# A change to a kernel

A Trainium2 kernel in raw Bass. Each change is traced through the code before it is run; then its result is given, and at the end why.

## The inputs

From the reference program:

~~~python
D_MODEL = 2048
BATCH = 1
SEQ = 256
DEPTH = 1
CHUNK = 64
MIX_WIDTH = D_MODEL
POOL_WIDTH = MIX_WIDTH // 2
POOL_WINDOWS = (2, 4, 8, 16)
POOL_GROUP = POOL_WIDTH // len(POOL_WINDOWS)
HGRN_WIDTH = MIX_WIDTH - POOL_WIDTH
HGRN_HEAD_DIM = 128
HGRN_HEADS = HGRN_WIDTH // HGRN_HEAD_DIM
IN_WIDTH = POOL_WIDTH + 4 * HGRN_WIDTH
D_FF = 4 * D_MODEL
EPS = 1e-6
GRID_W = 64
CTX_LEN = 256
N_MIXERS = 3
N_MOD = 6
NEG_INF = -1e30
D_FF_2 = 5632
FFN_CONV = 3
CHUNK_2 = 128
A_WIDTH = 2 * D_MODEL
A_GROUPS = 16
NA_HEADS = 16
NA_HEAD_DIM = D_MODEL // NA_HEADS
NA_KH_MAX = 8
NA_KW = 16
RNN_WIDTH = D_MODEL
RNN_HEADS = 16
RNN_HEAD_DIM = RNN_WIDTH // RNN_HEADS
RNN_CONV = 4
RG_C = 8.0
N_A_LAYERS = (DEPTH + N_MIXERS - 1) // N_MIXERS
N_B_LAYERS = (DEPTH + N_MIXERS - 2) // N_MIXERS
N_C_LAYERS = (DEPTH + N_MIXERS - 3) // N_MIXERS
_drawn_inputs = setup_inputs
def setup_inputs(seed=0):
    out = dict(first_inputs(seed))
    for name, value in second_inputs(seed + 1).items():
        if name != "x":
            out[name + "_2"] = value
    return out
def setup_inputs(seed=0):
    import zlib
    import numpy as np
    out = dict(_drawn_inputs(seed))
    spreads = {}
    factors = {'pool_b': 4.947,
     'ada_b_2': 2.673,
     'ffn_conv_b_2': 7.666,
     'a_g_v_2': 3.61,
     'a_b_s_2': 2.764}
    for name, (base, spread) in spreads.items():
        noise = np.random.default_rng([zlib.crc32(name.encode()), seed]).standard_normal(out[name].shape)
        drawn = base * np.exp(spread * noise) if base else spread * noise
        out[name] = jnp.asarray(drawn.astype(out[name].dtype))
    for name, factor in factors.items():
        out[name] = (out[name] * factor).astype(out[name].dtype)
    return out
~~~

## The kernel

This version passes the check below. Parts that the changes do not touch are left out, as marked.

~~~python
import concourse.bass as bass
from concourse import mybir
from contextlib import ExitStack, contextmanager
F32 = mybir.dt.float32
F32R = mybir.dt.float32r
I32 = mybir.dt.int32
ACT = mybir.ActivationFunctionType
ALU = mybir.AluOpType
AX = mybir.AxisListType
P = 128
T = 256
D = 2048
KT = D // P
NC = 512
MT = NC // P
UK = 2
UW = UK * NC
# ... lines 18 to 23 stand in the diff
HD = 128
POOLT = 8
WINDOWS = (2, 4, 8, 16)
PAD = 16
# ... lines 28 to 32 left out
G_OUT = 10
G_MLP = 14
G_AV = G_MLP + 32
G_AU = G_AV + 8
G_FF = G_AU + 16
# ... lines 38 to 41 left out
ADA_PER_GROUP = 4
ADA_GROUPS = 48
ADA_PER_VEC = 32
BY_POOL = (1, 3, 5, 6)
H_A, H_F = 16, 24
class Count:
    def __init__(self, sem):
        self.sem, self.done, self.off = sem, 0, 0
# ... lines 50 to 58 stand in the diff
def build(nc, xT, wstream, astream, cT, adab, gains, cwp, gvp, bsp, wsT, poolw, poolp, lbl, masks, corr, eye_in, out):
    ctx = ExitStack()
    with ctx:
        slab = ctx.enter_context(nc.sbuf_tensor("slab", [P, SPAN // 4], F32))
        base = nc.sbuf_base - SPAN
        at = [base]
        def region(size):
            o = at[0]
            at[0] += size
            assert at[0] <= base + SPAN, at[0] - base
            return o
        def place(name, offset, shape, dt=F32):
            return nc.alloc_sbuf_tensor_at(name, shape, dt, offset=offset)
        sem = lambda n: ctx.enter_context(nc.semaphore(n))
        KB = 1024
# ... lines 74 to 76 left out
        xs = place("xs", region(32 * KB), [P, KT, 2 * T], F32R)
# ... lines 78 to 83 left out
        o_vs = region(4 * KB)
        sqs = place("sqs", region(2 * KB), [P, 2 * T])
        t0 = place("t0", region(4 * KB), [P, 2, 2 * T])
        t1 = place("t1", region(4 * KB), [P, 2, 2 * T])
# ... lines 88 to 91 left out
        zt = place("zt", o_v, [P, MT, T])
        gt = place("gt", o_v + 4 * KB, [P, MT, T])
        acc = place("acc", o_out, [P, KT, T])
        aring = place("aring", o_ada, [P, 2, UW])
# ... lines 96 to 102 stand in the diff
        vv = place("vv", o_v + 16 * KB, [P, 2, HEADS * HD])
        oo = place("oo", o_v + 24 * KB, [P, HEADS, T])
        kk = place("kk", o_out, [P, 4 * T])
        bb = place("bb", o_out + 4 * KB, [P, 4 * T])
# ... lines 107 to 121 left out
        gain = place("gain", region(7 * 64), [P, 7, KT])
        cw = place("cw", region(2 * FF2T * 4 * 4), [P, 2 * FF2T, 4])
        gv = place("gv", region(128), [P, 32])
        ab = place("ab", region(6 * 64), [P, 6, KT])
        mod = place("mod", region(6 * 64), [P, 6, KT])
        sc_c = place("sc_c", region(64), [P, KT])
        geff = place("geff", region(64), [P, KT])
        asum = place("asum", region(64), [P, KT])
# ... lines 130 to 135 stand in the diff
        pp = place("pp", o_vs + 3 * KB, [P, 3, 8])
        lb2 = place("lb2", o_vs + 3 * KB + 96, [P, 2, 8])
        lbt = place("lbt", o_vs + 3 * KB + 160, [P, 8])
        oml = place("oml", o_vs + 3 * KB + 192, [P, 8])
        lbm = place("lbm", o_vs + 3 * KB + 224, [P, 8])
        cor = place("cor", o_vs + 3 * KB + 256, [P, 4, 16])
        cf = place("cf", o_vs + 3 * KB + 512, [P, KT])
        bank = [ctx.enter_context(nc.psum_tensor(f"bank{i}", [P, NC], F32)) for i in range(4)]
        mis = [ctx.enter_context(nc.psum_tensor(f"mis{i}", [P, NC], F32)) for i in range(4)]
        raw_arrived = [sem(f"raw_arrived{i}") for i in range(RING)]
# ... lines 146 to 161 left out
        sg_ready = sem("sg_ready")
        gate_ready = sem("gate_ready")
        ada_used = sem("ada_used")
        ada_sum = sem("ada_sum")
# ... lines 166 to 173 stand in the diff
        xs_lo = sem("xs_lo")
        mix_t = sem("mix_t")
        mix_hi = sem("mix_hi")
        mix_lo = sem("mix_lo")
# ... lines 178 to 202 left out
        x_sum = sem("x_sum")
# ... lines 204 to 218 left out
        def _(sp):
            def unit(n, slot):
                if not (isinstance(n, int) and n < RING):
                    sp.wait_ge(lo_ready, n - RING + 1)
                sp.dma_start(raw[:, slot, :], wstream[bass.ds(n, 1), :, :].rearrange("o p w -> p (o w)")
                             ).then_inc(raw_arrived[slot], 16)
            def ada(k, slot, wait=True):
                if wait:
# ... lines 227 to 237 stand in the diff
                sp.dma_start(dst[:], src).then_inc(par_arrived, 16)
            for i in range(RING):
                unit(i, i)
            for dst, src in ((pw, poolw), (pp, poolp), (lb2, lbl), (mk, masks), (cor, corr)):
                sp.dma_start(dst[:], src).then_inc(mix_arrived, 16)
# ... lines 243 to 256 stand in the diff
            for n in range(G_DT * GU + RING, UNITS):
                unit(n, n % RING)
            for i in range(4):
                sp.wait_ge(out_ready, i + 1)
                sp.dma_start(out[:, 4 * i:4 * i + 4, :], acc[:, 4 * i:4 * i + 4, :]).then_inc(out_sent, 16)
            sp.wait_ge(out_sent, 64)
        @block.tensor
        def _(pe):
            def feature_unit(src, kt0, n, slot, first, last, pb, wait=None):
                if wait is not None:
                    pe.wait_ge(*wait)
# ... lines 268 to 279 left out
            def token_unit(kt0, n, slot, first, last, pb, wait=None):
                if wait is not None:
                    pe.wait_ge(*wait)
# ... lines 283 to 293 left out
            def group(j, src, pb, n=None, wait=None, token=False, units=GU, s0=0, between=None):
                n = j * GU if n is None else n
                if not (isinstance(j, int) and j < 2):
                    pe.wait_ge(bank_free, j * 2 - 2)
                for u in range(units):
                    w = wait(u) if wait else None
                    if token:
                        token_unit(UK * u, n + u, (s0 + u) % RING, u == 0, u == units - 1, pb, w)
                    else:
# ... lines 303 to 316 stand in the diff
                        pe.wait_ge(ada_used, m * ADA_PER_VEC + ADA_PER_VEC)
                    if u in (5, 6):
                        for c in range(8 * (u - 5), 8 * (u - 4)):
                            mm = pe.transpose(mis[c // MT][:, (c % MT) * P:(c % MT + 1) * P],
                                              aacc[:, c * P:(c + 1) * P], eye[:, :])
                        mm.then_inc(ada_sum, 1)
# ... lines 323 to 385 left out
            for j in range(G_OUT):
# ... lines 387 to 397 left out
                group(j, xs, 2 * (j % 2), wait=xs0(0), token=j in (4, 5), between=between)
            for g in range(4):
# ... lines 400 to 402 left out
                group(G_OUT + g, hs, 2 * (g % 2), wait=lambda u: (mix_lo, u + 1), between=between)
            stats_of_sum(1)
            stats(2)
            with pe.Fori(0, 4) as q:
                with pe.Fori(0, 2) as p:
                    for a in range(2):
                        group(q * 8 + p * 2 + (G_MLP + a), xs, 2 * a, wait=xs0(1))
# ... lines 410 to 416 stand in the diff
                for a in range(2):
                    group(p * 2 + (G_AV + a), xs, 2 * a, wait=xs0(2), token=True)
            for a in range(2):
                group(G_AV + 6 + a, xs, 2 * a, wait=xs0(2), token=True, between=ada_reduce(4) if a else None)
# ... lines 421 to 431 left out
            for half in range(2):
                with pe.Fori(0, 2) as p:
                    for a in range(2):
                        group(p * 2 + (G_AU + 8 * half + a), xs, 2 * a, wait=xs0(2))
                        spatial(p * 2 + (4 * half + a))
                hid = lambda u: (hid_lo, 2 + 2 * (H_A + 4 * half + u // 2 + 1))
                with pe.Fori(0, 2 if half else 1) as p:
                    for a in range(2):
                        group(p * 2 + (G_AU + 8 * half + 4 + a), hs, 2 * a, wait=hid)
                if not half:
                    for a in range(2):
                        group(G_AU + 6 + a, hs, 2 * a, wait=hid, between=ada_reduce(5) if a else None)
            stats_of_sum(5)
            with pe.Fori(0, 2) as c:
                with pe.Fori(0, 4) as p:
                    for a in range(2):
                        group(c * 12 + p * 2 + (G_FF + a), xs, 2 * a, wait=xs0(3))
                with pe.Fori(0, 2) as p:
                    for a in range(2):
                        group(c * 12 + p * 2 + (G_FF + 8 + a), hs, 2 * a,
                              wait=lambda u: (hid_lo, c * 8 + (2 + 2 * (H_F + u // 2 + 1))))
            with pe.Fori(0, 3) as p:
                for a in range(2):
                    group(p * 2 + (G_FT + a), xs, 2 * a, wait=xs0(3))
            for g in range(4):
                group(G_DT + g, hs, 2 * (g % 2), n=G_DT * GU + g * DTU, units=DTU, s0=2 * (g % 2),
                      wait=lambda u: (hid_lo, 2 + 2 * (H_F + 8 + u // 2 + 1)))
            stats_of_sum(6)
        @block.scalar
        def _(act):
            step = Count(act_step)
            def link(ins):
                ins.then_inc(act_step, 1)
                step.done += 1
                act.wait_ge(act_step, step.value())
            def split(n, slot):
                act.wait_ge(raw_arrived[slot], rounds(n, slot))
                if not (isinstance(n, int) and n < RING):
                    act.wait_ge(unit_used, n - RING + 1)
# ... lines 471 to 483 stand in the diff
                    evac()
            def squares(s, src, first=0, last=8, ready=None):
                if last == 8:
                    link(act.activation(junk[:, :], one[:, :], ACT.Sqrt))
                for i in range(first, last):
                    if ready is not None:
                        act.wait_ge(*ready(i))
                    if 8 * s + i - 1 > 0:
# ... lines 492 to 502 stand in the diff
                        for m in range(2):
                            t = 2 * i + m
# ... lines 505 to 512 stand in the diff
                    act.activation(dst(b), bank[2 * (j % 2) + b][:, :], ACT.Copy).then_inc(bank_free, 1)
            def relu2(j, h, a, tile):
                act.wait_ge(unit_used, j * GU + GU)
                for b in range(2):
                    act.wait_ge(hid_lo, h * 2 + (b + 1))
                    act.activation(t0[:, b, :], bank[2 * a + b][:, :], ACT.Relu).then_inc(bank_free, 1)
                    act.wait_ge(bank_free, j * 2 + (b + 1))
                    link(act.activation(t1[:, b, :], t0[:, b, :], ACT.Square))
                    act.activation(hs[:, bass.ds(tile + 2 * b, 2), 0:T], t1[:, b, :], ACT.Copy).then_inc(hid_hi, 1)
            def gelu_v(j, g, a):
                act.wait_ge(unit_used, j * GU + GU)
                for b in range(2):
                    dst = vtok[:, b, bass.ds(g * NC, NC)]
                    act.activation(dst, bank[2 * a + b][:, :], ACT.Gelu_apprx_tanh).then_inc(bank_free, 1)
                    act.wait_ge(bank_free, j * 2 + (b + 1))
                    act.activation(t0[:, b, :], dst, ACT.Square, accum_out=ssv[:, b, bass.ds(g, 1)])
            def gelu_u(j, g, h, a, tile):
                act.wait_ge(unit_used, j * GU + GU)
                for b in range(2):
                    act.wait_ge(hid_lo, h * 2 + (b + 1))
                    act.activation(t0[:, b, :], bank[2 * a + b][:, :], ACT.Gelu_apprx_tanh).then_inc(bank_free, 1)
                for b in range(2):
                    act.wait_ge(prod_ready, g * 2 + (b + 1))
                    act.activation(hs[:, bass.ds(tile + 2 * b, 2), 0:T], t1[:, b, :], ACT.Copy).then_inc(hid_hi, 1)
            def conv(j, a, pair, off, h):
# ... lines 538 to 540 left out
                for b in range(2):
                    if off:
                        act.wait_ge(gate_ready, pair * 2 + (b + 1))
                    for m in range(2):
                        tile = pair * 4 + (off + 2 * b + m)
                        ins = act.activation(zt[:, 2 * b + m, :], bank[2 * a + b][:, m * T:(m + 1) * T], ACT.Identity,
                                             bias=cw[:, bass.ds(tile, 1), 3], scale=cw[:, bass.ds(tile, 1), 1])
                    ins.then_inc(zt_ready, 1)
            def gate(j, a, pair, h):
                conv(j, a, pair, 0, h)
                for b in range(2):
                    act.wait_ge(bank_free, j * 2 + (b + 1))
                    act.activation(gt[:, 2 * b:2 * b + 2, :], zt[:, 2 * b:2 * b + 2, :], ACT.Sigmoid
                                   ).then_inc(sg_ready, 1)
            def value(j, a, pair, h, tile):
                conv(j, a, pair, FF2T, h)
                for b in range(2):
                    act.wait_ge(prod_ready, pair * 2 + (b + 1 + 16))
                    act.activation(hs[:, bass.ds(tile + 2 * b, 2), 0:T], t1[:, b, :], ACT.Copy).then_inc(hid_hi, 1)
# ... lines 560 to 598 left out
            def root_heads(hf):
                h4 = slice(4 * hf, 4 * hf + 4)
                act.wait_ge(h_va, hf + 1)
                act.activation(sq8[:, h4, :], sq8[:, h4, :], ACT.Sqrt).then_inc(h_sd, 1)
            def mix_half(lo, hi):
                for i in range(lo, hi):
                    act.wait_ge(mix_t, i + 1)
                    src = mixf if i < 4 else oo
# ... lines 607 to 609 left out
            for j in range(G_OUT):
                def after(i, j=j):
# ... lines 612 to 635 left out
                def evac(j=j):
# ... lines 637 to 644 left out
            for g in range(4):
                def after(i, g=g):
# ... lines 647 to 652 left out
                def evac(j=G_OUT + g, g=g):
                    copy_out(lambda b: acc[:, 4 * g + 2 * b:4 * g + 2 * b + 2, :], j, j * GU)
                    group_squares(1, acc, j, g)
                body((G_OUT + g) * GU, evac, after=after)
# ... lines 657 to 668 stand in the diff
                        body(j * GU, lambda: group_squares(3, acc, j, g))
                else:
# ... lines 671 to 687 stand in the diff
            for half in range(2):
                with act.Fori(0, 2) as p:
                    for a in range(2):
                        j = p * 2 + (G_AU + 8 * half + a)
                        g = p * 2 + (4 * half + a)
                        body(j * GU, lambda: gelu_u(j, g, g + H_A, a, p * 8 + 4 * a))
                if half:
                    for g in range(4):
                        j = G_AU + 12 + g
                        body(j * GU, lambda: group_squares(5, x, j, g))
                else:
                    with act.Fori(0, 2) as p:
# ... lines 700 to 715 stand in the diff
                body((j + 1) * GU, lambda: value(j + 1, 1, p + 8, p + (H_F + 8), p * 4), late=True)
            for g in range(4):
                body(G_DT * GU + g * DTU, lambda: group_squares(6, x, G_DT + g, g), units=DTU, s0=2 * (g % 2))
            root(6)
        @block.gpsimd
        def _(pool):
# ... lines 722 to 731 left out
                    pool.tensor_copy(o[:, 1], v[:, :, 1, :]).then_inc(h_arg, 1)
                else:
                    pool.tensor_tensor(o[:, 1], v[:, :, 1, :], end, ALU.subtract).then_inc(h_arg, 1)
            for hf in range(2):
# ... lines 736 to 743 stand in the diff
                    else:
                        pool.wait_ge(sq_used, 8 * s + i)
                        pool.tensor_tensor(sqs[:, :], sqs[:, :], t0[:, i % 2, :], ALU.add).then_inc(sq_used, 1)
        @block.vector
        def _(dve):
            step = Count(dve_step)
            adas = Count(ada_used)
            def link(ins):
                ins.then_inc(dve_step, 1)
                step.done += 1
                dve.wait_ge(dve_step, step.value())
            def split(n, slot):
                dve.wait_ge(hi_ready, n + 1)
                dve.tensor_tensor(wlo[:, slot, :], raw[:, slot, :], whi[:, slot, :].bitcast(F32), ALU.subtract
                                  ).then_inc(lo_ready, 1)
            def ada(k, slot, kt, half):
                dve.wait_ge(ada_arrived[slot], (k - slot) * 8 + 16)
                a = aacc[:, half * UW:(half + 1) * UW]
# ... lines 762 to 768 stand in the diff
                    if i == units - 1 and not late:
# ... lines 770 to 805 stand in the diff
                        for t in range(2 * i, 2 * i + 2):
                            ins = dve.scalar_tensor_tensor(out=acc[:, t, :], in0=acc[:, t, :],
                                                           scalar=gain[:, g, t:t + 1], in1=rstd[:, :],
                                                           op0=ALU.mult, op1=ALU.mult)
                        ins.then_inc(term_ready, 1)
                    if i >= 1:
                        c = slice(2 * i - 2, 2 * i)
                        dve.wait_ge(term_ready, 8 * v + i)
                        dve.tensor_tensor(x[:, c, :], x[:, c, :], acc[:, c, :], ALU.add).then_inc(x_sum, 1)
            def make_xs(z, gn, shift=None, meanwhile=None):
                def normed(i):
                    if i >= 2:
                        dve.wait_ge(xs_lo, 8 * z + i - 1)
                    for m in range(2):
                        ins = dve.scalar_tensor_tensor(out=t1[:, i % 2, m * T:(m + 1) * T], in0=x[:, 2 * i + m, :],
                                                       scalar=gn[:, 2 * i + m:2 * i + m + 1], in1=rstd[:, :],
                                                       op0=ALU.mult, op1=ALU.mult)
                    ins.then_inc(nt_ready, 1)
                normed(0)
                for i in range(8):
                    if i < 7:
                        normed(i + 1)
                    dve.wait_ge(xs_hi, 8 * z + i + 1)
                    if shift is None:
                        dve.tensor_tensor(xs[:, 2 * i:2 * i + 2, T:2 * T],
                                          t1[:, i % 2, :].rearrange("p (a t) -> p a t", a=2),
                                          xs[:, 2 * i:2 * i + 2, 0:T].bitcast(F32), ALU.subtract).then_inc(xs_lo, 1)
                    else:
                        for m in range(2):
                            t = 2 * i + m
                            ins = dve.scalar_tensor_tensor(out=xs[:, t, T:2 * T], in0=t1[:, i % 2, m * T:(m + 1) * T],
                                                           scalar=shift[:, t:t + 1], in1=xs[:, t, 0:T].bitcast(F32),
                                                           op0=ALU.add, op1=ALU.subtract)
                        ins.then_inc(xs_lo, 1)
                    if meanwhile:
                        meanwhile(i)
# ... lines 842 to 851 left out
            def gated_into_x(n_done, a, tile, gate):
                dve.wait_ge(unit_used, n_done)
                for m in range(MT):
                    o = x[:, bass.ds(tile + m, 1), :]
                    ins = dve.scalar_tensor_tensor(out=o, in0=bank[2 * a + m // 2][:, (m % 2) * T:(m % 2 + 1) * T],
# ... lines 857 to 864 left out
            def spatial_gate(j, g, h, tile):
                for b in range(2):
                    dve.wait_ge(mixs_ready, g * 2 + (b + 1))
                    for m in range(2):
                        o = t1[:, b, m * T:(m + 1) * T].rearrange("p (c q) -> p c q", c=2)
                        ins = dve.scalar_tensor_tensor(
# ... lines 871 to 875 left out
                    dve.tensor_tensor(t1[:, b, :], t1[:, b, :], t0[:, b, :], ALU.mult).then_inc(prod_ready, 1)
                for b in range(2):
                    hidden_lo(h, tile, b)
            def conv(j, a, pair, off):
                for b in range(2):
                    dve.wait_ge(zt_ready, pair * 4 + (b + 1 + (2 if off else 0)))
                    for tap in (0, 2):
                        for m in range(2):
# ... lines 884 to 886 left out
                            ins = dve.scalar_tensor_tensor(out=o, in0=bank[2 * a + b][:, s:s + T - 1],
# ... lines 888 to 892 left out
            def gate(j, a, pair):
                conv(j, a, pair, 0)
                for b in range(2):
                    dve.wait_ge(sg_ready, pair * 2 + (b + 1))
                    g2 = gt[:, 2 * b:2 * b + 2, :]
                    dve.tensor_tensor(g2, g2, zt[:, 2 * b:2 * b + 2, :], ALU.mult).then_inc(gate_ready, 1)
# ... lines 899 to 961 left out
            def pooled(part):
# ... lines 963 to 971 left out
                for g in range(4):
                    s = (sa, sb_)[g % 2]
                    o = s[:, 2 * g:2 * g + 2, PAD:PAD + 16]
                    ins = dve.tensor_tensor(o, o, cor[:, g:g + 1, :].to_broadcast([P, 2, 16]), ALU.mult)
                link(ins)
                for g, w in enumerate(WINDOWS):
                    s = (sa, sb_)[g % 2]
                    o = uu[:, 2 * g:2 * g + 2, PAD:]
                    ins = dve.scalar_tensor_tensor(out=o, in0=s[:, 2 * g:2 * g + 2, PAD:], scalar=1.0 / w, in1=o,
                                                   op0=ALU.mult, op1=ALU.subtract)
                ins.then_inc(p_d, 1)
            def mix_lower(i):
                src = mixf if i < 4 else oo
# ... lines 985 to 1000 left out
            def norm_heads(hf):
# ... lines 1002 to 1007 left out
                for i in range(2 * hf, 2 * hf + 2):
                    link(dve.reciprocal(sq8[:, 2 * i:2 * i + 2, :], sq8[:, 2 * i:2 * i + 2, :]))
                    for h in range(2 * i, 2 * i + 2):
                        ins = dve.scalar_tensor_tensor(out=oo[:, h, :], in0=oo[:, h, :], scalar=pp[:, 2, h:h + 1],
# ... lines 1012 to 1017 stand in the diff
            ones128_t = place("ones128_t", o_hs + 31 * KB, [P, P])
            ones128 = ones128_t[:, :]
            dve.memset(ones128, 1.0)
            link(dve.memset(sc[:, :, :, :, :], 0.0))
# ... lines 1022 to 1040 left out
            for j in range(G_OUT):
                def after(i, j=j):
# ... lines 1043 to 1071 left out
            for g in range(4):
                def after(i, g=g):
# ... lines 1074 to 1078 left out
                    if (g, i) == (0, 2):
                        mix_lower(6)
                        mix_lower(7)
                body((G_OUT + g) * GU, lambda: None, after=after)
# ... lines 1083 to 1118 stand in the diff
                ins = dve.tensor_reduce(rv[:, b:b + 1], ssv[:, b, :], AX.X, ALU.add)
            link(ins)
            dve.tensor_scalar(rv[:, :], rv[:, :], 1.0 / AV, EPS, ALU.mult, ALU.add).then_inc(var_v, 1)
# ... lines 1122 to 1127 stand in the diff
                        j = p * 2 + (G_AU + 8 * half + a)
                        g = p * 2 + (4 * half + a)
                        kw = dict(k=(p * 2 + (40 + a)) * ADA_PER_GROUP, kt=p * 4 + 2 * a) if half == 0 else {}
                        body(j * GU, lambda: spatial_gate(j, g, g + H_A, p * 8 + 4 * a), pre=lambda: scaled_v(g), **kw)
                with dve.Fori(0, 2) as p:
                    for a in range(2):
                        j = p * 2 + (G_AU + 8 * half + 4 + a)
                        kw = dict(k=(p * 2 + (44 + a)) * ADA_PER_GROUP, kt=p * 4 + (8 + 2 * a)) if half == 0 else {}
                        body(j * GU, lambda: gated_into_x(j * GU + GU, a, p * 8 + 4 * a, 2), **kw)
                if half == 0:
                    ada_take(5)
            dve.wait_ge(ada_read, 6)
# ... lines 1140 to 1156 stand in the diff
                body((j + 1) * GU, lambda: value(j + 1, 1, p + 8, p + (H_F + 8), p * 4), late=True)
            for g in range(4):
                n = G_DT * GU + g * DTU
                body(n, lambda: gated_into_x(n + DTU, g % 2, 4 * g, 5), units=DTU, s0=2 * (g % 2))
            root(6)
            for t in range(KT):
                ins = dve.scalar_tensor_tensor(out=acc[:, t, :], in0=x[:, t, :], scalar=gain[:, 6, t:t + 1],
# ... lines 1164 to 1166 left out
def kernel(**inputs):
# ... lines 1168 to 1172 left out
    def units(w, cols, rows=None):
# ... lines 1174 to 1196 left out
    ada = get("ada_w_2")[0].reshape(KT, P, 6, 2, UW).transpose(2, 0, 3, 1, 4).reshape(-1, P, UW)
# ... lines 1198 to 1240 left out
~~~

## The check

Each version is built for the chip and then run in the instruction-level simulator with its race detector on. The run must end, and the outputs must be finite and agree with the reference within bounds. A version can fail by a data race, a semaphore race, a deadlock, NaN or inf, wrong values, a read of memory that it has not written, or a refusal by the build. The simulator fills memory that was never written with NaN and refuses most reads of bytes that still belong to an earlier tile.

## Change 1, to the kernel above

~~~diff
--- before.py
+++ after.py
@@ -18,6 +18,7 @@
 RING = 4
 GU = KT // UK
 EPS = 1e-6
+EARLY = 4
 SPAN = 218 * 1024
 RING_OF_POOL = 1024
 HEADS = 8
@@ -50,9 +51,9 @@
     def value(self):
         return self.off + self.done
     @contextmanager
-    def loop(self, i, trips, per):
+    def loop(self, i, trips, per, start=0):
         off, done = self.off, self.done
-        self.off = off + i * per
+        self.off = off + i * per - start * per
         yield
         assert self.done - done == per, (self.done - done, per)
         self.off, self.done = off, done + trips * per
@@ -96,7 +97,6 @@
         aacc = place("aacc", o_ada + 8 * KB, [P, D])
         rstd = place("rstd", o_vs, [P, T])
         ssa = place("ssa", o_vs + KB, [P, T])
-        ssb = place("ssb", o_vs + 2 * KB, [P, T])
         fg = place("fg", o_v, [P, HEADS, T])
         qq = place("qq", o_v + 8 * KB, [P, HEADS, T])
         mixf = place("mixf", o_v + 8 * KB, [P, HEADS, T])
@@ -130,6 +130,7 @@
         eye = place("eye", region(512), [P, P])
         inv = place("inv", region(512), [P, P])
         one = place("one", region(32), [P, 1])
+        eps = place("eps", region(32), [P, 1])
         junk = place("junk", region(32), [P, 1])
         ssv = place("ssv", region(64), [P, 2, 8])
         rv = place("rv", region(32), [P, 2])
@@ -166,8 +167,8 @@
         ada_read = sem("ada_read")
         sq_ready = sem("sq_ready")
         sq_used = sem("sq_used")
-        sq_sum = sem("sq_sum")
-        var_ready = sem("var_ready")
+        acc_clear = sem("acc_clear")
+        aacc_clear = sem("aacc_clear")
         sd_ready = sem("sd_ready")
         nt_ready = sem("nt_ready")
         xs_hi = sem("xs_hi")
@@ -227,11 +228,12 @@
                     sp.wait_ge(ada_used, k - 1)
                 sp.dma_start(aring[:, slot, :], astream[bass.ds(k, 1), :, :].rearrange("o p w -> p (o w)")
                              ).then_inc(ada_arrived[slot], 16)
-            def group(n, k=None, first=False):
+            def group(n, k=None, first=False, early=False):
                 for i in range(GU):
                     unit(n + i, i % RING)
-                    if k is not None and i < ADA_PER_GROUP:
-                        ada(k + i, i % 2, wait=not (first and i < 2))
+                    d = i - EARLY if early and i >= 2 else i
+                    if k is not None and (i < 2 or 2 <= d < ADA_PER_GROUP):
+                        ada(k + d, d % 2, wait=not (first and d < 2))
             for i in range(4):
                 sp.dma_start(x[:, 4 * i:4 * i + 4, :], xT[:, 4 * i:4 * i + 4, :]).then_inc(x_arrived[i], 16)
             for dst, src in ((gain, gains), (cw, cwp), (gv, gvp), (ab, adab), (cf, cT), (eye, eye_in)):
@@ -243,14 +245,15 @@
             with sp.Fori(0, G_MLP) as g:
                 group(g * GU + RING)
             sp.wait_ge(mix_lo, 8)
-            group(G_MLP * GU + RING, 0, first=True)
+            group(G_MLP * GU + RING, 0, first=True, early=True)
             with sp.Fori(1, 32) as g:
                 group(g * GU + (G_MLP * GU + RING), g * ADA_PER_GROUP)
+            group((G_MLP + 32) * GU + RING, 32 * ADA_PER_GROUP, early=True)
             sp.wait_ge(x_sum, 16)
             sp.dma_start(ws[:], wsT).then_inc(ws_arrived, 16)
             sp.dma_start(bs[:], bsp.rearrange("(o g) q -> o g q", o=1).to_broadcast([P, 16, P])
                          ).then_inc(ws_arrived, 16)
-            with sp.Fori(32, ADA_GROUPS) as g:
+            with sp.Fori(33, ADA_GROUPS) as g:
                 group(g * GU + (G_MLP * GU + RING), g * ADA_PER_GROUP)
             with sp.Fori(G_MLP + ADA_GROUPS, G_DT) as g:
                 group(g * GU + RING)
@@ -303,14 +306,19 @@
                         feature_unit(src, UK * u, n + u, (s0 + u) % RING, u == 0, u == units - 1, pb, w)
                     if between:
                         between(u)
+            def mean_of(src, first, last):
+                pe.matmul(bank[0][:, 0:T], inv[:, :], src[:, 0:T], start=first, stop=False)
+                return pe.matmul(bank[0][:, 0:T], inv[:, :], src[:, T:2 * T], start=False, stop=last)
             def stats(s):
                 for i in range(8):
                     pe.wait_ge(sq_ready, 8 * s + i + 1)
-                    pe.matmul(mis[2][:, :], inv[:, :], t0[:, i % 2, :], start=i == 0, stop=i == 7
-                              ).then_inc(sq_used, 1)
+                    mean_of(t0[:, i % 2, :], i == 0, i == 7).then_inc(sq_used, 1)
             def stats_of_sum(s):
-                pe.wait_ge(sq_used, 8 * s + 8)
-                pe.matmul(mis[2][:, :], inv[:, :], sqs[:, :], start=True, stop=True).then_inc(sq_sum, 1)
+                pe.wait_ge(sq_used, 8 * s + 6)
+                mean_of(sqs[:, :], True, False)
+                for i in (6, 7):
+                    pe.wait_ge(sq_ready, 8 * s + i + 1)
+                    mean_of(t0[:, i % 2, :], False, i == 7).then_inc(sq_used, 1)
             def ada_reduce(m):
                 def between(u):
                     if u == 5:
@@ -410,7 +418,6 @@
                 for g in range(4):
                     group(q * 8 + (G_MLP + 4 + g), hs, 2 * (g % 2), between=ada_reduce(q) if g == 3 else None,
                           wait=lambda u: (hid_lo, q * 8 + (2 + 2 * (u // 2 + 1))))
-            pe.wait_ge(ada_read, 4)
             stats_of_sum(3)
             stats(4)
             with pe.Fori(0, 3) as p:
@@ -471,13 +478,14 @@
                 act.activation(whi[:, slot, :], raw[:, slot, :], ACT.Copy).then_inc(hi_ready, 1)
             def rounds(n, slot):
                 return 16 * (n // RING + 1) if isinstance(n, int) else (n - slot) * 4 + 16
-            def body(n, evac, units=GU, s0=0, after=None, late=False):
+            def body(n, evac, units=GU, s0=0, after=None, late=False, done=0):
                 for i in range(units):
                     if i == units - 1 and not late:
                         evac()
                     if isinstance(n, int) and n + RING + i >= UNITS:
                         continue
-                    split(n + RING + i, (s0 + i) % RING)
+                    if i >= done:
+                        split(n + RING + i, (s0 + i) % RING)
                     if after:
                         after(i)
                 if late:
@@ -492,11 +500,11 @@
                         act.wait_ge(sq_used, 8 * s + i - 1)
                     act.activation(t0[:, i % 2, :], src[:, 2 * i:2 * i + 2, :], ACT.Square).then_inc(sq_ready, 1)
             def root(s):
-                act.wait_ge(var_ready, s + 1)
-                act.activation(ssa[:, :], ssb[:, :], ACT.Sqrt).then_inc(sd_ready, 1)
+                act.wait_ge(sq_used, 8 * s + 8)
+                act.activation(ssa[:, :], bank[0][:, 0:T], ACT.Sqrt, bias=eps[:, :]).then_inc(sd_ready, 1)
             def group_squares(s, src, j, g):
                 squares(s, src, 2 * g, 2 * g + 2, ready=lambda i: (bank_free, 2 * j + 1 + i % 2))
-            def split_xs(z, first=0, last=8, shift=None):
+            def split_xs(z, first=0, last=8, shift=None, meanwhile=None):
                 for i in range(first, last):
                     act.wait_ge(nt_ready, 8 * z + i + 1)
                     if shift is not None:
@@ -505,8 +513,12 @@
                             ins = act.activation(xs[:, t, 0:T], t1[:, i % 2, m * T:(m + 1) * T], ACT.Identity,
                                                  bias=shift[:, t:t + 1])
                         ins.then_inc(xs_hi, 1)
-                        continue
-                    act.activation(xs[:, 2 * i:2 * i + 2, 0:T], t1[:, i % 2, :], ACT.Copy).then_inc(xs_hi, 1)
+                    else:
+                        act.activation(xs[:, 2 * i:2 * i + 2, 0:T], t1[:, i % 2, :], ACT.Copy).then_inc(xs_hi, 1)
+                    if meanwhile:
+                        meanwhile(i)
+            def early_splits(j):
+                return lambda i: split(j * GU + RING + i - 2, i - 2) if 2 <= i < 2 + EARLY else None
             def copy_out(dst, j, n, units=GU):
                 act.wait_ge(unit_used, n + units)
                 for b in range(2):
@@ -657,12 +669,19 @@
             root(1)
             squares(2, x, ready=lambda i: (x_sum, i + 1))
             root(2)
-            split_xs(1)
-            def mlp_quarter(q, last):
-                with act.Fori(0, 2) as p, step.loop(p, 2, 4):
+            split_xs(1, meanwhile=early_splits(G_MLP))
+            def mlp_quarter(q, last=False, early=False):
+                def up(p, early=False):
                     for a in range(2):
                         j = q * 8 + p * 2 + (G_MLP + a)
-                        body(j * GU, lambda: relu2(j, q * 4 + p * 2 + a, a, p * 8 + 4 * a))
+                        body(j * GU, lambda: relu2(j, q * 4 + p * 2 + a, a, p * 8 + 4 * a),
+                             done=0 if a or not early else EARLY)
+                if early:
+                    up(0, True)
+                    up(1)
+                else:
+                    with act.Fori(0, 2) as p, step.loop(p, 2, 4):
+                        up(p)
                 if last:
                     for g in range(4):
                         j = G_MLP + 28 + g
@@ -671,17 +690,21 @@
                     with act.Fori(0, 2) as p:
                         for a in range(2):
                             body((q * 8 + p * 2 + (G_MLP + 4 + a)) * GU, lambda: None)
-            with act.Fori(0, 3) as q, step.loop(q, 3, 8):
-                mlp_quarter(q, False)
-            mlp_quarter(3, True)
+            mlp_quarter(0, early=True)
+            with act.Fori(1, 3) as q, step.loop(q, 2, 8, start=1):
+                mlp_quarter(q)
+            mlp_quarter(3, last=True)
             root(3)
             squares(4, x, ready=lambda i: (x_sum, i + 9))
             root(4)
-            split_xs(2, shift=mod[:, 0, :])
-            with act.Fori(0, 4) as p:
+            split_xs(2, shift=mod[:, 0, :], meanwhile=early_splits(G_AV))
+            def gated_values(p, early=False):
                 for a in range(2):
                     j = p * 2 + (G_AV + a)
-                    body(j * GU, lambda: gelu_v(j, p * 2 + a, a))
+                    body(j * GU, lambda: gelu_v(j, p * 2 + a, a), done=0 if a or not early else EARLY)
+            gated_values(0, True)
+            with act.Fori(1, 4) as p:
+                gated_values(p)
             act.activation(t0[:, 0, 0:1], one[:, :], ACT.Copy).then_inc(ssv_ready, 1)
             act.wait_ge(var_v, 1)
             act.activation(rv[:, :], rv[:, :], ACT.Sqrt).then_inc(sd_v, 1)
@@ -700,16 +723,22 @@
                         for a in range(2):
                             body((p * 2 + (G_AU + 4 + a)) * GU, lambda: None)
             root(5)
-            split_xs(3, shift=mod[:, 3, :])
-            with act.Fori(0, 2) as c:
-                with act.Fori(0, 4) as p:
+            split_xs(3, shift=mod[:, 3, :], meanwhile=early_splits(G_FF))
+            def ffn_chunk(c, early=False):
+                def up(p, early=False):
                     j = c * 12 + p * 2 + G_FF
                     pair = c * 4 + p
-                    body(j * GU, lambda: gate(j, 0, pair, pair + H_F), late=True)
+                    body(j * GU, lambda: gate(j, 0, pair, pair + H_F), late=True, done=EARLY if early else 0)
                     body((j + 1) * GU, lambda: value(j + 1, 1, pair, pair + H_F, p * 4), late=True)
+                if early:
+                    up(0, True)
+                with act.Fori(1 if early else 0, 4) as p:
+                    up(p)
                 with act.Fori(0, 2) as p:
                     for a in range(2):
                         body((c * 12 + p * 2 + (G_FF + 8 + a)) * GU, lambda: None)
+            ffn_chunk(0, early=True)
+            ffn_chunk(1)
             with act.Fori(0, 3) as p:
                 j = p * 2 + G_FT
                 body(j * GU, lambda: gate(j, 0, p + 8, p + (H_F + 8)), late=True)
@@ -736,8 +765,20 @@
                 pool.wait_ge(lg_sum, hf + 1)
                 for l in range(len(LEVELS)):
                     args(hf, l)
+            def clear_aacc(m):
+                pool.wait_ge(ada_sum, m * 2 + 2)
+                pool.memset(aacc[:, :], 0.0).then_inc(aacc_clear, 1)
             for s in BY_POOL:
-                for i in range(8):
+                if s == 3:
+                    pool.wait_ge(x_sum, 8)
+                    pool.memset(aacc[:, :], 0.0).then_inc(aacc_clear, 1)
+                    pool.memset(acc[:, :, :], 0.0).then_inc(acc_clear, 1)
+                    for m in range(3):
+                        clear_aacc(m)
+                if s == 5:
+                    clear_aacc(3)
+                    clear_aacc(4)
+                for i in range(6):
                     pool.wait_ge(sq_ready, 8 * s + i + 1)
                     if i == 0:
                         pool.tensor_copy(sqs[:, :], t0[:, 0, :]).then_inc(sq_used, 1)
@@ -762,7 +803,7 @@
                 dve.wait_ge(ada_used, k)
                 dve.scalar_tensor_tensor(out=a, in0=aring[:, slot, :], scalar=sc_c[:, bass.ds(kt, 1)], in1=a,
                                          op0=ALU.mult, op1=ALU.add).then_inc(ada_used, 1)
-            def body(n, evac, units=GU, s0=0, after=None, k=None, kt=None, pre=None, late=False):
+            def body(n, evac, units=GU, s0=0, after=None, k=None, kt=None, pre=None, late=False, done=0):
                 if pre:
                     pre()
                 for i in range(units):
@@ -770,36 +811,28 @@
                         evac()
                     if isinstance(n, int) and n + RING + i >= UNITS:
                         continue
-                    split(n + RING + i, (s0 + i) % RING)
-                    if k is not None and i < ADA_PER_GROUP:
-                        ada(k + i, i % 2, kt + i // 2, i % 2)
+                    if i >= done:
+                        split(n + RING + i, (s0 + i) % RING)
+                    d = i - done
+                    if k is not None and 0 <= d < ADA_PER_GROUP:
+                        ada(k + d, d % 2, kt + d // 2, d % 2)
                     if after:
                         after(i)
                 if late:
                     evac()
+            def early_splits(j):
+                return lambda i: split(j * GU + RING + i - 2, i - 2) if 2 <= i < 2 + EARLY else None
             def ada_take(m):
                 dve.wait_ge(ada_sum, m * 2 + 2)
-                dve.memset(aacc[:, :], 0.0)
                 for b in range(4):
                     ins = dve.tensor_reduce(asum[:, 4 * b:4 * b + 4], mis[b][:, :].rearrange("p (c k) -> p c k", c=4),
                                             AX.X, ALU.add)
                 link(ins)
                 dve.tensor_tensor(mod[:, bass.ds(m, 1), :], asum[:, :], ab[:, bass.ds(m, 1), :], ALU.add
                                   ).then_inc(ada_read, 1)
-            def mean(s):
-                if s in BY_POOL:
-                    dve.wait_ge(sq_sum, BY_POOL.index(s) + 1)
-                else:
-                    dve.wait_ge(sq_used, 8 * s + 8)
-                link(dve.tensor_copy(ssa[:, :], mis[2][:, 0:T]))
-                dve.scalar_tensor_tensor(out=ssb[:, :], in0=mis[2][:, T:2 * T], scalar=EPS, in1=ssa[:, :],
-                                         op0=ALU.add, op1=ALU.add).then_inc(var_ready, 1)
-            def invert(s):
+            def root(s):
                 dve.wait_ge(sd_ready, s + 1)
                 link(dve.reciprocal(rstd[:, :], ssa[:, :]))
-            def root(s):
-                mean(s)
-                invert(s)
             def normed_into_x(v, g):
                 for i in range(9):
                     if i < 8:
@@ -1012,6 +1045,7 @@
                                                        in1=sq8[:, h, :], op0=ALU.mult, op1=ALU.mult)
                     ins.then_inc(mix_t, 1)
             dve.memset(inv[:, :], 1.0 / D)
+            dve.memset(eps[:, :], EPS)
             dve.memset(one[:, :], 1.0).then_inc(cst, 1)
             dve.memset(t1[:, :, :], 0.0).then_inc(hid_lo, 2)
             dve.memset(kl[:, :, :], 0.0)
@@ -1083,36 +1117,51 @@
             root(1)
             normed_into_x(0, 1)
             root(2)
-            make_xs(1, gain[:, 2, :])
-            dve.memset(acc[:, :, :], 0.0)
-            link(dve.memset(aacc[:, :], 0.0))
-            def mlp_quarter(q):
-                with dve.Fori(0, 2) as p:
+            make_xs(1, gain[:, 2, :], meanwhile=early_splits(G_MLP))
+            dve.wait_ge(acc_clear, 1)
+            def mlp_quarter(q, early=False):
+                def up(p, early=False):
+                    dve.wait_ge(aacc_clear, q + 1)
                     for a in range(2):
                         j = q * 8 + p * 2 + (G_MLP + a)
                         g = q * 8 + p * 2 + a
                         h = q * 4 + p * 2 + a
                         body(j * GU, lambda: [hidden_lo(h, p * 8 + 4 * a, b) for b in range(2)],
-                             k=g * ADA_PER_GROUP, kt=p * 4 + 2 * a)
+                             k=g * ADA_PER_GROUP, kt=p * 4 + 2 * a, done=0 if a or not early else EARLY)
+                if early:
+                    up(0, True)
+                    up(1)
+                else:
+                    with dve.Fori(0, 2) as p:
+                        up(p)
                 with dve.Fori(0, 2) as p:
                     for a in range(2):
                         j = q * 8 + p * 2 + (G_MLP + 4 + a)
                         g = q * 8 + p * 2 + (4 + a)
                         body(j * GU, lambda: add_up(j, a, p * 8 + 4 * a), k=g * ADA_PER_GROUP, kt=p * 4 + (8 + 2 * a))
+            mlp_quarter(0, early=True)
+            ada_take(0)
+            with dve.Fori(1, 3) as q, step.loop(q, 2, 1, start=1):
+                mlp_quarter(q)
                 ada_take(q)
-            with dve.Fori(0, 4) as q, step.loop(q, 4, 1):
-                mlp_quarter(q)
-            dve.wait_ge(ada_read, 4)
+            mlp_quarter(3)
+            dve.wait_ge(ada_read, 3)
             link(dve.scalar_tensor_tensor(out=geff[:, :], in0=mod[:, 1, :], scalar=1.0, in1=gain[:, 4, :],
                                           op0=ALU.add, op1=ALU.mult))
             root(3)
             normed_into_x(1, 3)
             root(4)
-            make_xs(2, geff[:, :], shift=mod[:, 0, :])
-            with dve.Fori(0, 4) as p:
+            make_xs(2, geff[:, :], shift=mod[:, 0, :], meanwhile=early_splits(G_AV))
+            ada_take(3)
+            def gated_values(p, early=False):
                 for a in range(2):
                     j = p * 2 + (G_AV + a)
-                    body(j * GU, lambda: None, k=(p * 2 + (32 + a)) * ADA_PER_GROUP, kt=p * 4 + 2 * a)
+                    body(j * GU, lambda: None, k=(p * 2 + (32 + a)) * ADA_PER_GROUP, kt=p * 4 + 2 * a,
+                         done=0 if a or not early else EARLY)
+            dve.wait_ge(aacc_clear, 5)
+            gated_values(0, True)
+            with dve.Fori(1, 4) as p:
+                gated_values(p)
             ada_take(4)
             dve.wait_ge(ssv_ready, 1)
             for b in range(2):
@@ -1122,6 +1171,7 @@
             dve.wait_ge(sd_v, 1)
             link(dve.reciprocal(rv[:, :], rv[:, :]))
             dve.wait_ge(ws_arrived, 32)
+            dve.wait_ge(aacc_clear, 6)
             for half in range(2):
                 with dve.Fori(0, 2) as p, step.loop(p, 2, 4):
                     for a in range(2):
@@ -1140,17 +1190,26 @@
             link(dve.scalar_tensor_tensor(out=geff[:, :], in0=mod[:, 4, :], scalar=1.0, in1=gain[:, 5, :],
                                           op0=ALU.add, op1=ALU.mult))
             root(5)
-            make_xs(3, geff[:, :], shift=mod[:, 3, :])
-            with dve.Fori(0, 2) as c, step.loop(c, 2, 16):
-                with dve.Fori(0, 4) as p, step.loop(p, 4, 4):
+            make_xs(3, geff[:, :], shift=mod[:, 3, :], meanwhile=early_splits(G_FF))
+            def ffn_chunk(c, early=False):
+                def up(p, early=False):
                     j = c * 12 + p * 2 + G_FF
                     pair = c * 4 + p
-                    body(j * GU, lambda: gate(j, 0, pair), late=True)
+                    body(j * GU, lambda: gate(j, 0, pair), late=True, done=EARLY if early else 0)
                     body((j + 1) * GU, lambda: value(j + 1, 1, pair, pair + H_F, p * 4), late=True)
+                if early:
+                    up(0, True)
+                    with dve.Fori(1, 4) as p, step.loop(p, 3, 4, start=1):
+                        up(p)
+                else:
+                    with dve.Fori(0, 4) as p, step.loop(p, 4, 4):
+                        up(p)
                 with dve.Fori(0, 2) as p:
                     for a in range(2):
                         j = c * 12 + p * 2 + (G_FF + 8 + a)
                         body(j * GU, lambda: gated_into_x(j * GU + GU, a, p * 8 + 4 * a, 5))
+            ffn_chunk(0, early=True)
+            ffn_chunk(1)
             with dve.Fori(0, 3) as p, step.loop(p, 3, 4):
                 j = p * 2 + G_FT
                 body(j * GU, lambda: gate(j, 0, p + 8), late=True)
~~~

### Trace

1. The hunks in order.
- `EARLY = 4`; `Count.loop` gains `start`.
- `ssb` goes; `eps` takes 32 bytes; `acc_clear`, `aacc_clear` replace `sq_sum`, `var_ready`.
- SP `group(early=True)` moves ada DMAs 2, 3; the group with k = 128 is peeled ahead of `wait_ge(x_sum, 16)`.
- PE: statistics move from `mis[2]` to `bank[0][:, 0:T]`; `stats_of_sum` reads `t0` for i = 6, 7; `wait_ge(ada_read, 4)` goes.
- ACT: `body(done)`, `root` reads `bank[0]` with `bias=eps`, four early splits inside `split_xs`, loops peeled.
- Pool: memsets of `acc`, `aacc`; sums i = 0..5 only.
- DVE: early splits, shifted ada, `mean` removed, `ada_take(3)` moved, new waits, loops peeled.

2. `sq_used` counts. For s in BY_POOL, Pool adds 6 and PE adds 2, so each s still gives 8. Can PE and Pool increments mix? PE waits `8 * s + 6` before its first matmul, so Pool's six come first. ACT's square i = 6 waits `8s+5` (Pool has read slot 0 at i = 4), and i = 7 waits `8s+6`. ACT `root` waits `8s+8`, the last matmul. For s + 1, Pool's copy into `sqs` follows `sq_ready`, which follows ACT's `root(s)`. The counts agree.

3. `bank[0]` accumulation. Only the first matmul has `start=True`; later ones add onto columns 0:256 (1 KiB, one bank). `inv` = 1/D over both halves gives the mean; Sqrt with bias EPS equals the old sum. ScalarE may read PSUM.

4. Can a statistic overwrite `bank[0]` before the previous group is evacuated? For s = 1, the last even group is G_OUT+2 = 12. Pool's i = 4, 5 need squares that wait `bank_free` 2·12+1 = 25 and 26, and PE waits `sq_used` 14. The same `ready` lambda covers s = 3, 5, 6. Closed by `(bank_free, 2 * j + 1 + i % 2)`.

5. Can PE overwrite the mean before ACT reads it? `stats(2)` waits `sq_ready` 17, raised by an ACT square that waits `x_sum` 1; DVE raises that after `wait_ge(sd_ready, 2)`, the completion of the read. After `stats(2)`, `stats(4)` and `stats_of_sum(5)`, the next group uses `xs0`; its definition is left out. The xs it consumes comes after `sd_ready`, provided the first unit waits.

6. `eps`. DVE writes it just before `memset(one).then_inc(cst, 1)`, the position `inv` already depends on. ACT's first `root` waits `sq_used` 8, from PE matmuls that read `inv`, and those need `cst`. The `cst` waits themselves are left out.

7. Early splits at G_MLP. ACT's `body(13 * 8)` splits units 108..115; early splits are 14·8+4+0..3 = 116..119, slots 0..3. ACT waits `unit_used` 113 for unit 116: PE must finish unit 112, the first of group 14, which needs `xs_lo` for tiles 0, 1. That is raised at DVE's i = 0, before i = 2. At i = 5, unit 119 needs unit 115, tiles 6, 7, i = 3. DVE at i = 2 has issued `normed(3)` before waiting `hi_ready` 117, and ACT issues split 116 after `xs_hi` of i = 2. No cycle. `body(done=4)` resumes at unit 120, so `hi_ready` and `lo_ready` stay sequential.

8. SP early group, n = 116, k = 0. i = 0, 1: d = 0, 1, issued. i = 2..5: d = −2..1, neither condition. i = 6, 7: d = 2, 3. Order: u116, a0, u117, a1, u118..u121, u122, a2 (waits `ada_used` 1), u123, a3 (waits 2). DVE: i = 4: split 120, ada 0; i = 5: split 121, ada 1; split 122, ada 2; split 123, ada 3. u122 needs `lo_ready` 119, met early. Each wait is reachable.

9. SP group k = 128, n = 46·8+4 = 372, G_AV = 46. a128 waits `ada_used` 127, met inside `mlp_quarter(3)`. u372 needs `lo_ready` 369, also from `mlp_quarter(3)`. u376 needs `lo_ready` 373, the early split in `make_xs(2)`, which needs only u372. a130 waits `ada_used` 129: DVE ada 128 needs `ada_take(3)`, `aacc_clear` 5 and split 376, all reachable. `ws` arrives later; its reader waits `ws_arrived` 32. G_FF (j = 70) has no ada, and the SP loop's plain `lo_ready` waits suffice.

10. `aacc_clear`. Value 1 from the first memset; `clear_aacc(0..2)` give 2..4, matching `q + 1` for q = 1..3. `clear_aacc(3)`, `(4)` give 5, 6. Each memset waits `ada_sum` 2m+2, the transposes' completion; these followed `ada_used` 32(m+1). Cycle check: Pool finishes `clear_aacc(2)` before the s = 3 sums; `ada_sum` 6 arrives in quarter 2. `clear_aacc(4)` needs `ada_sum` 10 from the G_AV groups, before s = 5. None blocks. The increments come one at a time except the first pair, on different semaphores.

11. First Pool memsets. `acc` was last read by `normed_into_x(0, 1)`, whose eighth add raises `x_sum` 8; ACT's s = 1 squares of `acc` precede that through `sd_ready`. Could `aacc` alias live mixer data? `o_ada` is defined in left-out lines; the printed SP wait `mix_lo` 8 before writing `aring` marks the release of that region, and `x_sum` 8 comes after it. If `o_ada` overlapped `xs` or `x`, the earlier memset would matter; `xs` and `aring` are used together through the MLP, so `xs` is separate. DVE waits `acc_clear` 1 before `add_up`.

12. Removed `pe.wait_ge(ada_read, 4)`. It kept the statistics off `mis[2]` until `ada_take(3)`; they now use `bank[0]`. Does `ada_reduce(4)` overwrite `mis` before the moved `ada_take(3)` reads it? It waits `ada_used` 160; DVE issues ada 128..159 after `ada_take(3)`, whose reduces end in `link(ins)`. Closed. For m = 1..3 the same chain holds, since `ada_take(q)` precedes the next quarter. `mod[:, 1]` and `mod[:, 0]` are covered by `ada_read` 3; `mod[:, 3]` is read after `ada_read` 6. `asum` is rewritten by `ada_take(4)` after ada instructions and waits many steps later, as between other takes.

13. Step counters. ACT `relu2` links twice per group: the early quarter counts 8 directly. In `loop(q, 2, 8, start=1)` the offset is (q−1)·8, the inner loop adds 2·4 = 8, and the assert holds. DVE `loop(q, 2, 1, start=1)` has one link per `ada_take`. `loop(p, 3, 4, start=1)` gives 4 + 12 = 16 per chunk, the old total.

14. Peeled bodies now have integer `j`, so `rounds` takes `16 * (n // RING + 1)`: n = 120 gives 496; the other form, (120−0)·4+16, is 496. `isinstance` skips fire only for n < 4 or near UNITS. `bass.ds` with integers already occurs in the evacuations of integer groups only where left out; `ada_take(4)` passes an integer to `bass.ds` in printed code. The removed `mean` carried a link guarding `ssa`; ACT's next write to `ssa` follows squares that depend on DVE work after the reciprocal's `link`.

15. No fault follows from the printed lines. The riskiest new access is the statistic in `bank[0]`, closed against earlier groups by the `bank_free` waits of `group_squares` and `pe.wait_ge(sq_used, 8 * s + 6)`, and against later ones through `sd_ready`. The residual risk lies in `xs0`, the `cst` waits and the s = 0 code, which are left out. The forecast is a pass.

Verdict before the run: it passes the check (chance of passing: 72 in 100).

### Result

The version passed the check.

## Why change 1 passed

A near version deadlocked:

~~~text
DeadlockException: Deadlock detected!
simulate(): machine quiescent with 14 timeline(s) still parked — deadlock:
  Core 0: DVE waits for ACT, ACT waits for SP, SP waits for DVE.
  The program has branches, so an instruction said to be still to come may never run.
  Core 0: DVE is stuck at I-14722 (TensorTensor, kernel.py:796): hi_ready (Sem114) is 119 and must be >= 120. ACT I-10712 (Activation, kernel.py:476) would add 1, but comes 1 instruction after I-10711, where ACT is stuck; 352 more instructions would add to it.
  Core 0: ACT is stuck at I-10711 (Event
~~~

From that version to this one:

~~~diff
--- before.py
+++ after.py
@@ -229,9 +229,10 @@
                 sp.dma_start(aring[:, slot, :], astream[bass.ds(k, 1), :, :].rearrange("o p w -> p (o w)")
                              ).then_inc(ada_arrived[slot], 16)
-            def group(n, k=None, first=False):
+            def group(n, k=None, first=False, early=False):
                 for i in range(GU):
                     unit(n + i, i % RING)
-                    if k is not None and i < ADA_PER_GROUP:
-                        ada(k + i, i % 2, wait=not (first and i < 2))
+                    d = i - EARLY if early and i >= 2 else i
+                    if k is not None and (i < 2 or 2 <= d < ADA_PER_GROUP):
+                        ada(k + d, d % 2, wait=not (first and d < 2))
             for i in range(4):
                 sp.dma_start(x[:, 4 * i:4 * i + 4, :], xT[:, 4 * i:4 * i + 4, :]).then_inc(x_arrived[i], 16)
@@ -245,12 +246,13 @@
                 group(g * GU + RING)
             sp.wait_ge(mix_lo, 8)
-            group(G_MLP * GU + RING, 0, first=True)
+            group(G_MLP * GU + RING, 0, first=True, early=True)
             with sp.Fori(1, 32) as g:
                 group(g * GU + (G_MLP * GU + RING), g * ADA_PER_GROUP)
+            group((G_MLP + 32) * GU + RING, 32 * ADA_PER_GROUP, early=True)
             sp.wait_ge(x_sum, 16)
             sp.dma_start(ws[:], wsT).then_inc(ws_arrived, 16)
             sp.dma_start(bs[:], bsp.rearrange("(o g) q -> o g q", o=1).to_broadcast([P, 16, P])
                          ).then_inc(ws_arrived, 16)
-            with sp.Fori(32, ADA_GROUPS) as g:
+            with sp.Fori(33, ADA_GROUPS) as g:
                 group(g * GU + (G_MLP * GU + RING), g * ADA_PER_GROUP)
             with sp.Fori(G_MLP + ADA_GROUPS, G_DT) as g:
~~~

The fragile place is the order of SP's queue. DVE now runs splits 116..119 inside `make_xs(1, ...)` and issues ada 0 only after split 120 (`d = i - done`). SP runs its waits in program order, so no wait on `ada_used` may precede units 116..120. The rule comes from the code.

`d = i - EARLY if early and i >= 2 else i`, with `early=True`, keeps it. Ada DMA 2 (`sp.wait_ge(ada_used, k - 1)`, value 1) moves behind unit 122, and DMA 3 behind unit 123.

The near version issued unit 118, then DMA 2, which waited for `ada_used` 1 before unit 119 was loaded. DVE's split of unit 119 waits `hi_ready` 120. The message shows this: 119 against 120 at I-14722. ACT's copy I-10712 would raise it, but ACT is stuck at I-10711, where the message is cut. It states that ACT waits for SP, and the only wait in ACT's `split` that SP's DMAs raise is `raw_arrived`, here of slot 3. That closes DVE → ACT → SP → DVE.

The old order was safe before the change, because DVE issued ada 0 right after split 116. The peeled group with k = 128 avoids the same cycle at G_AV, where DMA 130 would wait `ada_used` 129 ahead of unit 375 (not run).

On a chip. No chip run of this version is shown, and a pass in the simulator leaves that open.

The trace in hindsight. The forecast was right. Step 8 decided it: its SP order and its wait values (1, 2, `lo_ready` 119) recount correctly, and step 9 covers k = 128. Step 15 ranked `bank[0]` as the riskiest place, while the near version failed on SP order.

Step 14 is false in "only where left out": the printed `gated_into_x(n + DTU, g % 2, 4 * g, 5)` passes an integer to `bass.ds(tile + m, 1)`. Step 9 is false in "needs only u372": ACT's split of unit 372 also waits `unit_used` 369, which needs PE's first unit of G_AV; the step's conclusion stands.

Steps 5 (`xs0`), 6 (the `cst` waits) and 11 (`o_ada`) rested on left-out lines. The pass settles them for the simulator's check only.

To carry over. When consumer work is hoisted earlier on one engine, replay the DMA-issuing queue in program order with real semaphore values. Check that none of its waits (here `ada_used`) whose increment now comes after the hoisted work precedes a load that the hoisted work needs.
